# A change to a kernel

A Trainium2 kernel in raw Bass. Each change is traced through the code before it is run; then its result is given, and at the end why.

## The inputs

From the reference program:

~~~python
D_MODEL = 1024
BATCH = 1
SEQ = 512
DEPTH = 2
DEC_BATCH = 8
DEC_SEQ = 16
PAST_LEN = 1024
CHUNK = 64
A_HEADS = 16
A_HEAD_DIM = 64
A_WIDTH = A_HEADS * A_HEAD_DIM
A_DECAY_RANK = 64
A_ICLR_RANK = 64
A_GATE_RANK = 128
A_COLS = 3 * A_WIDTH + A_DECAY_RANK + A_ICLR_RANK + A_GATE_RANK
A_GN_EPS = 64e-5
B_HEADS = 4
B_KEY_DIM = 256
B_VAL_DIM = 512
B_QK_WIDTH = B_HEADS * B_KEY_DIM
B_V_WIDTH = B_HEADS * B_VAL_DIM
B_COLS = 2 * B_QK_WIDTH + 2 * B_V_WIDTH
GATE_COLS = 2 * D_MODEL
IN_COLS = A_COLS + B_COLS + GATE_COLS
FFN_HIDDEN = 4 * D_MODEL
ROPE_BASE = 10000.0
NORM_EPS = 1e-6
kernel_name = 'hybrid_rwkv7_retention_streaming_encoder_step'
_drawn_inputs = setup_inputs
def setup_inputs(seed: int = 0) -> dict:
    key = jax.random.key(seed)
    ks = jax.random.split(key, 32)
    f32 = jnp.float32
    def nrm(i, shape, scale):
        return jax.random.normal(ks[i], shape, f32) * scale
    return {
        'x_prompt': nrm(0, (BATCH, SEQ, D_MODEL), 1.0),
        'x_sample': nrm(1, (DEC_BATCH, DEC_SEQ, D_MODEL), 1.0),
        'state_shift': nrm(2, (DEPTH, DEC_BATCH, A_COLS), 1.0),
        'state_rwkv': nrm(3, (DEPTH, DEC_BATCH, A_HEADS, A_HEAD_DIM, A_HEAD_DIM), 0.3),
        'state_ret': nrm(4, (DEPTH, DEC_BATCH, B_HEADS, B_KEY_DIM, B_VAL_DIM), 0.3),
        'c_prompt': nrm(5, (BATCH, D_MODEL), 1.0),
        'c_sample': nrm(6, (DEC_BATCH, D_MODEL), 1.0),
        'ada_w': nrm(7, (DEPTH, D_MODEL, 6 * D_MODEL), 0.5 * D_MODEL ** -0.5),
        'ada_b': nrm(8, (DEPTH, 6 * D_MODEL), 0.02),
        'norm_pre': 1.0 + nrm(9, (DEPTH, 2, D_MODEL), 0.02),
        'norm_post': 1.0 + nrm(10, (DEPTH, 2, D_MODEL), 0.02),
        'w_in': nrm(11, (DEPTH, D_MODEL, IN_COLS), D_MODEL ** -0.5),
        'a_mu': jax.random.uniform(ks[12], (DEPTH, A_COLS), f32, 0.0, 1.0),
        'a_w0': jax.random.uniform(ks[13], (DEPTH, A_WIDTH), f32, -6.0, -1.0),
        'a_w2': nrm(14, (DEPTH, A_DECAY_RANK, A_WIDTH), 0.1),
        'a_a0': nrm(15, (DEPTH, A_WIDTH), 0.1),
        'a_a2': nrm(16, (DEPTH, A_ICLR_RANK, A_WIDTH), 0.5 * A_ICLR_RANK ** -0.5),
        'a_g2': nrm(17, (DEPTH, A_GATE_RANK, A_WIDTH), A_GATE_RANK ** -0.5),
        'a_kk': 0.85 + nrm(18, (DEPTH, A_WIDTH), 0.05),
        'a_ka': 1.0 + nrm(19, (DEPTH, A_WIDTH), 0.05),
        'a_rk': nrm(20, (DEPTH, A_HEADS, A_HEAD_DIM), 0.1),
        'a_ln_w': 1.0 + nrm(21, (DEPTH, A_WIDTH), 0.02),
        'a_ln_b': nrm(22, (DEPTH, A_WIDTH), 0.02),
        'w_branch_a': nrm(23, (DEPTH, A_WIDTH, D_MODEL), A_WIDTH ** -0.5),
        'w_branch_b': nrm(24, (DEPTH, B_V_WIDTH, D_MODEL), B_V_WIDTH ** -0.5),
        'w_out': nrm(25, (DEPTH, D_MODEL, D_MODEL), D_MODEL ** -0.5),
        'w_ffn_up': nrm(26, (DEPTH, D_MODEL, FFN_HIDDEN), D_MODEL ** -0.5),
        'w_ffn_down': nrm(27, (DEPTH, FFN_HIDDEN, D_MODEL), FFN_HIDDEN ** -0.5),
    }
def setup_inputs(seed=0):
    import zlib
    import numpy as np
    out = dict(_drawn_inputs(seed))
    spreads = {}
    factors = {'norm_post': 4.794, 'a_ln_w': 8.0, 'a_ln_b': 8.0}
    for name, (base, spread) in spreads.items():
        noise = np.random.default_rng([zlib.crc32(name.encode()), seed]).standard_normal(out[name].shape)
        drawn = base * np.exp(spread * noise) if base else spread * noise
        out[name] = __import__('jax').numpy.asarray(drawn.astype(out[name].dtype))
    for name, factor in factors.items():
        out[name] = (out[name] * factor).astype(out[name].dtype)
    return out
~~~

## The kernel

This version passes the check below. Parts that the changes do not touch are left out, as marked.

~~~python
import numpy as np
import concourse.bass as bass
from concourse import mybir
from contextlib import ExitStack
F32 = mybir.dt.float32
F32R = mybir.dt.float32r
ACT = mybir.ActivationFunctionType
ALU = mybir.AluOpType
D = 1024
DEPTH = 2
SEQ, DEC_B, DEC_T, PAST = 512, 8, 16, 1024
TOK = SEQ + DEC_B * DEC_T
HALF = TOK // 2
NBLK = TOK // 128
PB = SEQ // 128
KD = D // 128
# ... lines 17 to 26 left out
SCR = 20508
C_ID, C_BD, C_ONE = 0, 128, 256
# ... lines 29 to 81 left out
        g = 1.0 - 2.0 ** (-5.0 - h)
        d = np.arange(SEQ)[None, :] - i[:, None]
        k[:, K_MW + SEQ * h:K_MW + SEQ * (h + 1)] = np.where(d >= 0, g ** np.maximum(d, 0), 0) * scale
        d = i[None, :] - i[:, None]
        k[:, K_MS + 128 * h:K_MS + 128 * (h + 1)] = np.where((d >= 0) & same, g ** np.maximum(d, 0), 0) * scale
        k[:, K_QD + DEC_T * h:K_QD + DEC_T * (h + 1)] = g ** (np.arange(DEC_T) + 1.0)
        for b in range(PB):
            k[:, K_KP + PB * h + b] = g ** (SEQ - 1.0 - (128 * b + i)) * scale
        for e in range(2):
            k[:, K_KS + 2 * h + e] = np.where(i // DEC_T % 2 == e, g ** (DEC_T - 1.0 - i % DEC_T), 0) * scale
    return c, k
Z_ALL = 12 * RH
GATE0 = Z_ALL + 8
SPILLED = Z_ALL + 16
STORED = SPILLED - 2
FILLS = ["fa"] + [f"f{p}" for p in range(PAIRS)] + ["fz"]
OWN_TILES = dict(zip(FILLS, [3, 6] + [7] * (PAIRS - 2) + [10, 3]))
POINTS = {"in": 2, "v": 1, "s": 1, "y": 1, "x": 1, "t": 1, "z": 1, "lt": 0, "la": 2, "lb": 2, "lb6": 1, "uw": 1, "ca": 1, "cb": 1, "cb3": 3, "pre": 1, "pre1": 2, "pre2": 2, "post": 2, "end": 99}
def filler(l, name):
    g = number_jobs()[0][l, name]
    first = sum(OWN_TILES[n] for n in FILLS[:FILLS.index(name)])
    out = [("own", first + i) for i in range(OWN_TILES[name])]
    if name[1].isdigit() and int(name[1]) < PAIRS - 1:
        out[1:1] = [("rkv", i) for i in range(3)]
    return [(g + i, *o) for i, o in enumerate(out)]
def jobs_of_layer():
    jobs = [("lora", 2, 8, "a"), ("rkv0", 3, 8, "a")]
    jobs += [(n, OWN_TILES[n] + 3 * (n[1].isdigit() and int(n[1]) < PAIRS - 1), 8, "a") for n in FILLS]
    jobs.append(("ba", 8, 8, "v"))
    for h in range(RH):
        jobs.append((f"bb{h}", 8, 4, "v"))
    jobs.append(("out", 8, 8, "v"))
    for f in range(8):
        jobs.append((f"up{f}", 4, 8, "a"))
        jobs.append((f"down{f}", 8, 4, "v"))
    return jobs
def number_jobs():
    start, freed_by, kt = {}, [], []
    for l in range(DEPTH):
        for name, n, k, by in jobs_of_layer():
            start[l, name] = len(freed_by)
            freed_by += [by] * n
            kt += [k] * n
    return start, freed_by, kt
def rw_groups(lv):
    return (0, 1, 2) if lv < S_LEVELS else (0, 1)
def group_blocks(g):
    return range(4 * g, min(4 * g + 4, 2 * NBLK))
TURNS = (("v", 4), ("v", 0), ("v", 1), ("v", 2), ("v", 3), ("k", 4, 0), ("k", 1, 2), ("k", 3))
STEPS = [(b, k) for b in (0, 1, 4, 5) for k in range(2)]
LEVEL_GROUPS = [f"{lv}.{g}" for lv in range(1, LEVELS) for g in rw_groups(lv)]
STAGES = {
    "pe_tr": [f"{w}{b}" for b in range(NBLK) for w in "ts"],
    "pe_in": ["z", "lt0", "lt1", "lt2"] + [f"{w}{lv}.{g}" for lv in range(1, LEVELS) for w in "TX" for g in rw_groups(lv)] + ["uw"],
    "pe_gn": ["gn1", "rows", "over", "gate"],
    "pe_pr": ["wi0", "wi1", "ss", "kb", "bs"],
    "pe_ch": ["new0", "sT", "u1", "new1", "su", "u2", "us", "new2", "u3", "new3", "y", "snew", "spo", "sout"],
    "ve_tr": [n for b in range(NBLK) for n in [f"s{2 * b}", f"s{2 * b + 1}"] + [f"e{b // 2}"] * (b % 2 or b == PB)],
    "ve_in": ["x0.0", "x0.1", "x0.2"] + [f"T{n}" for n in LEVEL_GROUPS],
    "ve_gn": ["yc", "var", "gr", "gm", "ya"],
    "ve_pr": ["sk", "kr", "rk", "kb", "bo", "ea", "ab"],
    "ve_ch": ["u0", "ss1", "u1", "ss2", "u2", "u4", "ss3", "um", "u3", "ss4", "snew"],
    "ac_tr": [f"t{b}" for b in range(NBLK)],
    "ac_in": ["z"] + [f"X{n}" for n in LEVEL_GROUPS] + ["uw"],
    "ac_gn": ["sq", "sd"],
    "ac_pr": ["sig0", "sig1", "sq", "nr", "ea", "exp"],
    "ac_ch": ["sT", "su", "y", "spo", "sout"],
    "pe_rt": [f"a{i}" for i in range(8)] + ["st0", "s0", "s1", "st1", "s2", "s3", "st2", "s4", "y0", "st3", "y1", "st4", "y2", "x0", "y3",
                                           "st5", "x1", "st6", "x2", "st7", "ys", "x3", "sp0", "rs", "sp1", "xs"],
    "ve_rt": ["ks", "st0", "p0", "p1", "st1", "p2", "p3", "st2", "p4", "st3", "r0", "r1", "st4", "r2", "m0", "r3", "st5", "m1", "lo0",
              "st6", "m2", "lo1", "st7", "m3", "lo2", "r4", "lo3", "m4", "lo4"],
    "ac_rt": [f"a{i}" for i in range(8)] + ["sd0", "sd1", "e0", "sd2", "e1", "sd3", "e2", "e3", "hi0", "hi1", "hi2", "sq4", "sd4", "e4", "sp0",
                                            "hi3", "sp1", "hi4"],
    "ve_ro": ["rope"],
}
ADA_N = 256
ADA_LAYER = 6 * D // ADA_N
ADA_FIRST = 2 * D // ADA_N
ADA_OUT = (0, 0, 2, 2, 2, 2, 2, 2)
ADA_POST, ADA_PRE = 4, 1
# ... lines 162 to 167 stand in the diff
    return [f"{name}.{i}" for i in range(8)]
def pre_marks(tag):
    out = []
    for j in range(5):
        out += [f"hx{tag}.{j}"] * (j < 4) + [f"h{tag}.{j - 1}"] * (j > 0)
    return out
def count_marks(head, tail):
    out = []
    for l in range(DEPTH):
        out += [(l, n) for n in head(l)]
        out += [(l, n) for n in tail(l)]
    assert len(set(out)) == len(out)
    return {k: n + 1 for n, k in enumerate(out)}
def marks_pe():
    return count_marks(lambda l: (["par", "ct"] + [f"x{b}" for b in range(NBLK)]) * (l == 0) + ["n0", "n0b"],
                       lambda l: ["mix", "mixb", "nsh", "n1", "n1b"] + ["next"] * (l < DEPTH - 1) + ["ffn", "ffnb"] + four("o") * (l == DEPTH - 1))
def marks_ve():
    return count_marks(lambda l: ["q0", "var0", "rs0"] + pre_marks("0") + ["lora"],
                       lambda l: ["mg0", "mg1", "ms0", "mg2", "ms1", "mg3", "ms2", "ms3", "qm", "varm", "rsm"] + four("xm") + ["x1", "q1", "var1", "rs1"] + pre_marks("1") + ["mod2"] * (l == 0) + ["qf", "varf", "rsf"] + four("xf") + ["x2"])
def marks_ac():
    return count_marks(lambda l: (["silu", "par", "ct"] + [f"x{b}" for b in range(NBLK)] + four("sq0") + ["sd0", "mod"] if l == 0 else four("sq0") + ["sd0"]) + four("hi0") + ["lora"],
                       lambda l: ["mh0", "mh1", "mh2", "mh3"] + eight("sqm") + ["mod1"] * (l == 0) + ["sdm", "nsh"] + four("sq1") + ["sd1"] + four("hi1") + ["mod2"] * (l == 0) + ["next"] * (l < DEPTH - 1) + eight("sqf") + ["sdf"] + ["modn"] * (l < DEPTH - 1) + four("o") * (l == DEPTH - 1))
def build(nc, io, outs, scratch):
    START, FREED_BY, KT = number_jobs()
    TILES = len(FREED_BY)
    PEV, VEV, ACV = marks_pe(), marks_ve(), marks_ac()
    def freed(g, by):
        return FREED_BY[:g].count(by)
    with ExitStack() as ctx:
        def sb(name, cols, dt=F32):
            return ctx.enter_context(nc.sbuf_tensor(name, [128, cols], dt))
        def sem(name):
            return ctx.enter_context(nc.semaphore(name))
        h_hi, h_lo = sb("h_hi", KD * TOK, F32R), sb("h_lo", KD * TOK, F32R)
        r_hi, r_lo = sb("r_hi", 4 * TOK, F32R), sb("r_lo", 4 * TOK, F32R)
        w_raw, w_hi, w_lo = sb("w_raw", 2 * D), sb("w_hi", 2 * D, F32R), sb("w_lo", 2 * D, F32R)
        c1 = sb("c1", NC1)
        par = sb("par", 162)
        mod = sb("mod", 48 * NSTREAM)
        mulp = sb("mulp", 4 * 8 * NSTREAM)
        nsh = sb("nsh", A_T * NSTREAM)
        psh = sb("psh", A_T * DEC_B)
        lw = sb("lw", 2 * D)
        acc = sb("acc", KD * TOK)
        ct = sb("ct", 8 * 32)
        scr = sb("scr", SCR)
        ps = ctx.enter_context(nc.psum_tensor("ps", [128, 8, 512], F32))
        def tiles(buf, n=TOK):
            return buf[:].rearrange("p (t n) -> p t n", n=n)
        H = (tiles(h_hi), tiles(h_lo))
        R = (tiles(r_hi), tiles(r_lo))
        WR, WH, WL = (b[:].rearrange("p (s k n) -> p s k n", s=2, n=128) for b in (w_raw, w_hi, w_lo))
        ACC = tiles(acc)
        ident, bones, ones = c1[:, C_ID:C_ID + 128], c1[:, C_BD:C_BD + 128], c1[:, C_ONE:C_ONE + 128]
        MOD = mod[:].rearrange("p (t s) -> p t s", s=NSTREAM)
        MUL = mulp[:].rearrange("p (w t s) -> p w t s", w=4, s=NSTREAM)
        NSH = nsh[:].rearrange("p (t s) -> p t s", s=NSTREAM)
        PSH = psh[:].rearrange("p (t s) -> p t s", s=DEC_B)
        P_ADA, P_PRE, P_POST, P_MU = 0, 48, 64, 80
        P_W0, P_A0, P_KK, P_KA, P_RK, P_LW, P_LB = (106 + 8 * i for i in range(7))
        def cut(at, cols, n=None):
            v = scr[:, at:at + cols]
            return (v.rearrange("p (t n) -> p t n", n=n) if n else v), at + cols
        X, at = cut(0, KD * TOK, TOK)
        S1, at = cut(at, KD * TOK, TOK)
        XR, at2 = cut(at, NBLK * D, D)
        TM, at3 = cut(at, 2 * TOK, TOK)
        FT, at3 = cut(at3, 2 * TOK, TOK)
        RS, at3 = cut(at3, TOK)
        RT = RS[:, 0:2 * NBLK].rearrange("p (b q) -> p b q", q=2)
        at4 = 2 * KD * TOK + 8192
        PR, at4 = cut(at4, 256)
        CR, at4 = cut(at4, D)
        SH2, at4 = cut(at4, 2 * 128, 128)
        CT = ct[:].rearrange("p (k n) -> p k n", n=32)
        AWS, at4 = cut(2 * KD * TOK + 3200, 2 * KD * ADA_N, KD * ADA_N)
        NSR, at4 = cut(at4, 7 * 128)
        TM0, _ = cut(2 * KD * TOK, KD * ADA_N)
        assert at4 <= 2 * KD * TOK + 8192
        ROW, _ = cut(SCR - 2 * ADA_N, 2 * ADA_N, ADA_N)
# ... lines 248 to 292 left out
        ZT, _ = cut(SCR - 2 * TOK, 2 * TOK, TOK)
# ... lines 294 to 312 left out
        H_MW, H_MS, H_QD, H_KP, H_KS = (C2[:, 2 * TOK + a:2 * TOK + a + n] for a, _, n in HEAD_CONSTS)
        cosT, sinT = C2[:, 0:TOK], C2[:, TOK:2 * TOK]
        MS, _ = cut(2 * KD * TOK, KD * TOK, TOK)
        G1, _ = cut(KD * TOK, KD * TOK, TOK)
# ... lines 317 to 319 left out
        ve_order, ac_order = sem("ve_order"), sem("ac_order")
# ... lines 321 to 330 left out
        ada_used, ada_row, ada_turned = sem("ada_used"), sem("ada_row"), sem("ada_turned")
# ... lines 332 to 348 left out
        def two_banks(b):
            return ps[:, b:b + 2, 0:HALF]
# ... lines 351 to 357 left out
        def weight_of(l, name, i):
            if name == "lora":
# ... lines 360 to 366 left out
            if name in FILLS:
                _, kind, i = filler(l, name)[i]
# ... lines 369 to 381 left out
        def job_tiles(eng, l, name, tile, peel=0):
            g0 = START[l, name]
            n = dict((j[0], j[1]) for j in jobs_of_layer())[name]
            if n < 8 or name in FILLS or name == "ba":
                for i in range(n):
                    tile(g0 + i, i, (g0 + i) % 2)
                return
            for i in range(peel):
                tile(g0 + i, i, (g0 + i) % 2)
            with eng.Fori(peel // 2, n // 2) as turn:
                for s in range(2):
                    tile(turn * 2 + (g0 + s), turn * 2 + s, (g0 + s) % 2)
# ... lines 394 to 396 left out
        def part_of(l, name, emit, each=1):
            tiles_, units = units_in(name)
            at_ = [0]
            def point(where):
                count = POINTS[where if where in POINTS else where.rstrip("0123456789")] * each
                for _ in range(min(count, tiles_ * units - at_[0])):
# ... lines 403 to 416 left out
        def _(sp):
# ... lines 418 to 442 left out
            for l in range(DEPTH):
                if l == 0:
                    for n in range(ADA_FIRST):
                        if n == 4:
                            load_tile(l, "lora")
# ... lines 448 to 451 left out
                for name, *_ in jobs_of_layer()[l == 0:]:
                    load_tile(l, name)
        @block.gpsimd
        def _(po):
# ... lines 456 to 547 left out
                            wait_stage(po, "ac_rt", n, "sp1")
                        po.dma_start(outs[4][l, 0, h, 128 * k:128 * k + 128], YT[:, 2 if k == 0 else 0]).then_inc(kp_out, 16)
                    if h < RH - 1:
                        state(h + 1, 2)
                        wait_stage(po, "ve_rt", n, "lo4")
                        gates(h + 1)
                wait_stage(po, "ve_rt", RH * l + RH - 1, "lo4")
                po.wait_ge(kp_out, 32 * RH * (l + 1))
                for i in range(3):
                    po.wait_ge(sr_out[i], 16 * ((32 * (l + 1) - i + 2) // 3))
                po.wait_ge(m_out, 16 * (l + 1))
                for t in range(KD):
                    if t >= 3:
                        po.wait_ge(psum_read_v, freed(START[l, f"bb{RH - 1}"] + t - 2, "v"))
                    po.dma_start(G1[:, t], scratch["z"][Z_ALL + t]).then_inc(m_in[t], 16)
                    po.dma_start(MS[:, t], scratch["m"][:, t]).then_inc(m_in[t], 16)
                wait_mark(po, "ve", l, "mg3")
                po.dma_start(X, scratch["x"]).then_inc(x_back, 16)
                if l == 0:
                    for m in range(ADA_FIRST, ADA_AHEAD + 2):
                        ada_load(m)
                if l == 0:
                    for m in range(ADA_AHEAD + 2, ADA_AHEAD + ADA_POST + 2):
                        ada_load(m)
                wait_mark(po, "ac", l, "nsh")
                for g in range(4):
                    n = min(7, A_T - 7 * g) * 128
                    po.dma_start(outs[2][l][:, 896 * g:896 * g + n], NSR[32 * g:32 * g + 1, 0:n]).then_inc(sh_out, 16)
                    po.dma_start(outs[5][l][:, 896 * g:896 * g + n], NSR[32 * g + 1:32 * g + NSTREAM, 0:n]).then_inc(sh_out, 16)
                if l == 0:
                    for m in range(ADA_AHEAD + ADA_POST + 2, 2 * ADA_LAYER):
                        ada_load(m)
            for j in range(4):
                wait_mark(po, "ac", DEPTH - 1, f"o.{j}")
                cols = slice(256 * j, 256 * j + 256)
                po.dma_start(outs[0][0].rearrange("(b p) n -> p b n", p=128)[:, :, cols], XR[:, 0:PB, cols]).then_inc(y_out, 16)
                po.dma_start(outs[1].rearrange("b t n -> (b t) n")[:, cols], XR[:, PB, cols]).then_inc(y_out, 16)
            po.wait_ge(y_out, 16 * 8)
            po.wait_ge(sh_out, 128 * DEPTH)
        @block.tensor
        def _(pe):
            mark_n = [0]
            def mark(ins, *key):
                mark_n[0] += 1
                assert PEV[key] == mark_n[0], (key, mark_n)
                ins.then_inc(pe_mark, 1)
            def mm(out, lhsT, rhs, start=True, stop=True):
                return pe.matmul(out, lhsT, rhs, start=start, stop=stop, skip_group_check=True)
            def tr(out, in_):
                n = in_.shape[0]
                return pe.transpose(out, in_, c1[0:n, C_ID:C_ID + n])
            def psum_clear(g):
                pe.wait_ge(psum_read_a, freed(g, "a"))
                if freed(g, "v"):
                    pe.wait_ge(psum_read_v, freed(g, "v"))
            def operand_of(name, k, part):
                in_r = k < 4 if name == "ba" else int(name[2:]) % 2 if name[:2] == "bb" else name[:2] == "do"
                return (R if in_r else H)[part][:, k]
            ada_n, to_turn = [0], []
            def ada_turn():
                m = to_turn.pop()
                pe.wait_ge(ada_row, m + 1)
                for j in range(2):
                    t = 2 * (m % ADA_LAYER) + j
                    last = mm(ps[:, turned_bank(m), NSTREAM * t:NSTREAM * t + NSTREAM], ROW[:, m % 2, 128 * j:128 * j + 128], c1[:, C_SEL:C_SEL + NSTREAM])
                last.then_inc(ada_turned, 1)
            def ada(count):
                for m in range(ada_n[0], ada_n[0] + count):
                    if m < ADA_FIRST:
                        pe.wait_ge(ada_first[m], 16)
                    else:
                        pe.wait_ge(ada_in[m % 2], 16 * ((m - ADA_FIRST) // 2 + 1))
                    if m >= 2:
                        pe.wait_ge(ada_row, m - 1)
                    w = ada_tile(m)
                    for k in range(KD):
                        g = 32 * (k % 4)
                        last = mm(ps[g:g + 32, 4 + m % 2, 0:ADA_N], CT[:, k], w[:, k], k < 4, k >= 4)
                    last.then_inc(ada_used, 1)
                    if to_turn:
# ... lines 628 to 633 stand in the diff
                by = FREED_BY[g0]
                def operand(k, part):
                    return operand_of(name, k, part)
                behind = name in ("rkv0", "out") or name[:2] in ("bb", "do") or (name[:2] == "up" and name != "up0")
                if not behind or parts:
                    psum_clear(g0)
                def step(s, k):
                    for n_, (w, x) in enumerate(((WH, operand(k, 0)), (WH, operand(k, 1)), (WL, operand(k, 0)))):
                        for hf in range(2):
                            last = mm(ps[:, 2 * s + hf, 0:HALF], w[:, s, k], x[:, HALF * hf:HALF * hf + HALF],
                                      start=(k == 0 and n_ == 0), stop=(k == kt - 1 and n_ == 2))
                    return last
                def high_step(s, k):
                    for w in (WH, WL):
                        for hf in range(2):
                            mm(ps[:, 2 * s + hf, 0:HALF], w[:, s, k], operand(k, 0)[:, HALF * hf:HALF * hf + HALF], k == 0 and w is WH, False)
                def low_step(s, k):
                    for hf in range(2):
                        last = mm(ps[:, 2 * s + hf, 0:HALF], WH[:, s, k], operand(k, 1)[:, HALF * hf:HALF * hf + HALF], False, k == kt - 1)
                    return last
                if parts and name[:2] == "bb":
                    pe.wait_ge(lo_done, g0 + 2)
                    for hf, part in enumerate(parts):
                        wait_stage(pe, "ve_rt", *part)
                        for t in range(2):
                            s = (g0 + t) % 2
                            for k in range(kt):
                                for n_, (w, x) in enumerate(((WH, 0), (WH, 1), (WL, 0))):
                                    last = mm(ps[:, 2 * s + hf, 0:HALF], w[:, s, k], operand(k, x)[:, HALF * hf:HALF * hf + HALF],
                                              start=(k == 0 and n_ == 0), stop=(k == kt - 1 and n_ == 2))
                            if hf == 1:
                                last.then_inc(mm_done, 1)
# ... lines 666 to 671 stand in the diff
                                high_step((g0 + t) % 2, k)
                        wait_mark(pe, "ve", *part)
                        for t in range(2):
                            for k in (2 * j, 2 * j + 1):
                                last = low_step((g0 + t) % 2, k)
                            if j == len(parts) - 1:
                                last.then_inc(mm_done, 1)
                def tile(g, i, s):
                    if parts and isinstance(i, int) and i < 2:
                        return
                    pe.wait_ge(lo_done, g + 1)
                    if not isinstance(i, int) or i >= 2:
                        pe.wait_ge(psum_read_a if by == "a" else psum_read_v, i + (freed(g0, by) - 1))
                    elif behind:
                        psum_clear(g - 1)
                    for k in range(kt):
                        if name[:2] == "do" and isinstance(i, int) and i == 0:
                            pe.wait_ge(tmp_used, 32 * l + 4 * int(name[-1]) + k + 1)
                        last = step(s, k)
                    last.then_inc(mm_done, 1)
                if beside:
                    for i in range(8):
                        tile(g0 + i, i, (g0 + i) % 2)
                        beside(i)
                else:
                    job_tiles(pe, l, name, tile, 2)
            def channel_sums(mat, src, n, bank):
                for hf in range(2):
                    for i in range(n):
                        last = mm(ps[:, bank + hf, 0:HALF], mat, src[:, i, HALF * hf:HALF * hf + HALF], i == 0, i == n - 1)
                return last
            stage_n = {n: 0 for n in STAGES}
            def done(ins, stage, n, name):
                stage_n[stage] += 1
                assert stage_value(stage, n, name) == stage_n[stage], (stage, n, name)
                ins.then_inc(stage_sem[stage], 1)
            def head_sums(src):
                for b in range(NBLK):
                    last = mm(token_rows[:, b], src[:, block_of(b)], c1[:, C_HM:C_HM + 2])
                return last
            def over_channels(rows):
                for b in range(NBLK):
                    last = tr(five_blocks(5)[:, block_of(b)], rows[:, block_of(b)])
                return last
            def units_of(l, name, each=1):
                g0, units = START[l, name], units_in(name)[1]
                def unit(i, q):
                    g = g0 + i
                    if q == 0:
                        pe.wait_ge(lo_done, g + 1)
                        psum_clear(g)
                    for k in (2 * q, 2 * q + 1):
                        if i == 0 and name == "ba":
                            pe.wait_ge(ya_lo, PAIRS * l + max(4, k + 1))
                        for n_, (w, part) in enumerate(((WH, 0), (WH, 1), (WL, 0))):
                            for hf in range(2):
                                last = mm(ps[:, hf, 0:HALF], w[:, g % 2, k], operand_of(name, k, part)[:, HALF * hf:HALF * hf + HALF],
                                          start=(k == 0 and n_ == 0), stop=(q == units - 1 and k == 2 * q + 1 and n_ == 2))
                    if q == units - 1:
                        last.then_inc(mm_done, 1)
                return part_of(l, name, unit, each)
            def prepare(l, p):
                n, ch = PAIRS * l + p, block_of(p)
                lora2 = lambda bank, q, hf: mm(ps[:, bank, 0:HALF], lw[half(q), ch], ZL[half(q), 0, HALF * hf:HALF * hf + HALF])
                if p:
                    wait_stage(pe, "ac_in", n - 1, "z")
                if p >= 2:
                    wait_stage(pe, "ve_gn", n - 2, "ya")
                lora2(5, 0, 0)
                done(lora2(6, 1, 0), "pe_pr", n, "wi0")
                yield
                wait_stage(pe, "ac_pr", n, "sig0")
                lora2(7, 0, 1)
                done(lora2(5, 1, 1), "pe_pr", n, "wi1")
                yield
                wait_stage(pe, "ac_pr", n, "sq")
                done(head_sums(t1), "pe_pr", n, "ss")
                yield
                yield
                wait_stage(pe, "ve_pr", n, "kr")
# ... lines 752 to 754 left out
                done(channel_sums(bones, t1[:, None, :], 1, 5), "pe_pr", n, "bs")
                yield
            def group_norm(l, p):
# ... lines 758 to 762 left out
                done(channel_sums(bones, yb[:, None, :], 1, 5), "pe_gn", n, "gn1")
# ... lines 764 to 774 left out
                for hf in range(2):
                    last = mm(ps[:, 5 + hf, 0:HALF], lw[:, D + 128 * p:D + 128 * p + 128], ZL[:, 1, HALF * hf:HALF * hf + HALF])
# ... lines 777 to 780 left out
            def beside_of(l, p):
                if p:
                    yield from group_norm(l, p - 1)
                else:
                    for _ in range(8):
# ... lines 786 to 788 left out
            def rwkv(l, p):
# ... lines 790 to 823 left out
                for g in range(3):
                    W("ve_tr", f"e{g}")
                    for m in group_blocks(g):
                        for d in range(2):
                            last = mm(ps[half(d), 2 + g, 64 * (m % 4):64 * (m % 4) + 64], LTI[half(d), m, half(d)], ident[half(d), half(d)])
# ... lines 829 to 876 left out
                for c in range(PB):
                    if c:
# ... lines 879 to 882 left out
                        if c == 2:
                            W("ac_ch", "su")
                            for q in range(2):
                                last = mm(ps[:, 2 + q, 64 * PB:64 * PB + 64], SU[half(q), :], ident[half(q), half(q)], False, True)
# ... lines 887 to 934 left out
                for _ in side:
# ... lines 936 to 1108 left out
            for l in range(DEPTH):
# ... lines 1110 to 1131 left out
                gemm(l, "lora", [(l, f"h0.{j}") for j in range(4)])
                gemm(l, "rkv0")
                wait_mark(pe, "ac", l, "lora")
                pe.wait_ge(lw_in, 48 * (l + 1))
                point = units_of(l, "fa")
                for i, _ in enumerate(prepare(l, 0)):
# ... lines 1138 to 1142 left out
                for _ in group_norm(l, PAIRS - 1):
# ... lines 1144 to 1153 left out
                for t in range(A_T):
                    g, j = 32 * (t // 7), t % 7
                    last = mm(ps[g:g + NSTREAM, 2 + j // 4, 128 * (j % 4):128 * (j % 4) + 128], NSH[:, t], ident)
# ... lines 1157 to 1185 left out
        def _(ac):
# ... lines 1187 to 1201 left out
            def ada_rows(count):
                for m in range(ada_n[0], ada_n[0] + count):
# ... lines 1204 to 1208 left out
                ada_n[0] += count
# ... lines 1210 to 1214 left out
            def gemm(l, name, beside=None):
                g0, n, kt = START[l, name], *next((j[1], j[2]) for j in jobs_of_layer() if j[0] == name)
                t0 = 32 * l + (4 * int(name[2:]) if name[:2] == "up" else 0)
                def tile(g, i, s):
                    par_ = i % 2 if isinstance(i, int) else (s - g0) % 2
                    if FREED_BY[g0] == "a":
                        ac.wait_ge(mm_done, g + 1)
                        src = two_banks(2 * s)
                        if name == "lora":
# ... lines 1224 to 1233 left out
            def job_tail(l, name, tile, beside):
                g0 = START[l, name]
# ... lines 1236 to 1238 left out
                if beside:
                    for i in range(8):
                        both(g0 + i, i, (g0 + i) % 2)
# ... lines 1242 to 1251 left out
            def job_tiles_ve(eng, l, name, tile):
                g0 = START[l, name]
                n, kt = next((j[1], j[2]) for j in jobs_of_layer() if j[0] == name)
                if n != 8:
                    for i in range(n):
                        tile(g0 + i, i, (g0 + i) % 2)
                    return
                cur_kt[0] = kt
                for i in range(2):
                    tile(g0 + i, i, (g0 + i) % 2)
                with eng.Fori(1, n // 2 - 1) as turn:
                    for s in range(2):
                        tile(turn * 2 + (g0 + s), turn * 2 + s, (g0 + s) % 2)
                for i in range(n - 2, n):
                    tile(g0 + i, i, (g0 + i) % 2)
# ... lines 1267 to 1318 left out
            def high_parts_of(l, name, each):
                g0, units = START[l, name], units_in(name)[1]
                def beside(i, q):
                    if q == units - 1:
                        split_next(g0 + i, (g0 + i) % 2)
                return part_of(l, name, beside, each)
            def prepare(l, p):
                n = PAIRS * l + p
                col = lambda c: par[:, c + p:c + p + 1]
                lo_, hi_ = slice(0, HALF), slice(HALF, TOK)
                wait_stage(ac, "pe_pr", n, "wi0")
                do(lam[:, lo_], ps[:, 5, 0:HALF], ACT.Sigmoid, bias=col(P_W0))
                do(ic[:, lo_], ps[:, 6, 0:HALF], ACT.Sigmoid, bias=col(P_A0))
# ... lines 1332 to 1334 left out
                do(lam[:, hi_], ps[:, 7, 0:HALF], ACT.Sigmoid, bias=col(P_W0))
                do(ic[:, hi_], ps[:, 5, 0:HALF], ACT.Sigmoid, bias=col(P_A0))
# ... lines 1337 to 1376 left out
            def beside_of(l, p):
                if p:
                    yield from group_norm(l, p - 1)
                else:
                    for _ in range(8):
# ... lines 1382 to 1384 left out
            def rwkv(l, p):
# ... lines 1386 to 1451 left out
                for _ in side:
# ... lines 1453 to 1570 left out
            for l in range(DEPTH):
# ... lines 1572 to 1597 left out
                high_part(l, "0", START[l, "lora"])
                ac.wait_ge(x_out, 16 * (l + 1))
                wait_mark(ac, "ve", l, "h0.3")
                gemm(l, "lora")
                wait_mark(ac, "ve", l, "lora")
                do(ZL[0:64, 0], ZL[0:64, 0], ACT.Tanh)
                do(ZL[:, 1], ZL[:, 1], ACT.Sigmoid)
                mark(l, "lora")
# ... lines 1606 to 1608 left out
                for i, _ in enumerate(prepare(l, 0)):
# ... lines 1610 to 1614 left out
                for _ in group_norm(l, PAIRS - 1):
# ... lines 1616 to 1644 left out
                high_part(l, "1", START[l, "up0"])
# ... lines 1646 to 1672 left out
        def _(ve):
# ... lines 1674 to 1696 left out
            def gemm(l, name, beside=None):
                g0 = START[l, name]
                n, kt = next((j[1], j[2]) for j in jobs_of_layer() if j[0] == name)
                up0 = 32 * l + (4 * int(name[2:]) if name[:2] == "up" else 0)
                ga0 = freed(g0, "a")
                def tile(g, i, s):
                    par_ = i % 2 if isinstance(i, int) else (s - g0) % 2
                    src = two_banks(2 * s)
                    if name[:2] in ("bb", "ou", "do"):
# ... lines 1706 to 1709 left out
                        else:
                            ve.wait_ge(psum_read_v, i + (freed(g0, "v") - 7))
                            ve.tensor_tensor(dst, src, dst, ADD).then_inc(psum_read_v, 1)
                    elif name[:2] == "up":
# ... lines 1714 to 1716 left out
                        ve.wait_ge(up_sq, i + (up0 + 1))
# ... lines 1718 to 1723 left out
                if n != 8 or beside:
                    for i in range(n):
                        both(g0 + i, i, (g0 + i) % 2)
                    return
                cur_kt[0] = kt
                for i in range(2):
                    both(g0 + i, i, (g0 + i) % 2)
                with ve.Fori(1, n // 2 - 1) as turn:
                    for s in range(2):
                        both(turn * 2 + (g0 + s), turn * 2 + s, (g0 + s) % 2)
                for i in range(n - 2, n):
                    both(g0 + i, i, (g0 + i) % 2)
# ... lines 1736 to 1921 left out
            def beside_of(l, p):
                if p:
                    yield from group_norm(l, p - 1)
                else:
                    for _ in range(8):
# ... lines 1927 to 1929 left out
            def rwkv(l, p):
# ... lines 1931 to 1934 left out
                for b in range(NBLK):
# ... lines 1936 to 1943 left out
                    if b % 2 or b == PB:
                        g = b // 2
                        ms = slice(4 * g, 2 * b + 2)
                        tt(LTI[:, ms], LTI[:, ms], ident[:, None, :].to_broadcast([128, 2 * b + 2 - 4 * g, 128]), ADD)
# ... lines 1948 to 2013 left out
                for _ in side:
# ... lines 2015 to 2021 left out
            def rope(l, h):
# ... lines 2023 to 2025 left out
                for j in (0, 2):
                    for hf in range(2):
                        sl = slice(HALF * hf, HALF * hf + HALF)
# ... lines 2029 to 2046 left out
            def sums_of(l, name, each):
                g0, units = START[l, name], units_in(name)[1]
                def beside(i, q):
                    g = g0 + i
# ... lines 2051 to 2053 left out
                    if q == units - 1:
# ... lines 2055 to 2065 left out
                        else:
                            ve.wait_ge(psum_read_v, i + (freed(g0, "v") - 7))
# ... lines 2068 to 2070 left out
            def retention(l, h, own_turning):
# ... lines 2072 to 2106 left out
                for i in range(8):
# ... lines 2108 to 2112 left out
                    if i == 3:
                        point("in")
                        for _ in own_turning:
# ... lines 2116 to 2175 left out
                for _ in turning:
# ... lines 2177 to 2179 left out
            for l in range(DEPTH):
# ... lines 2181 to 2195 left out
                gemm(l, "lora")
# ... lines 2197 to 2199 left out
                mark(l, "lora")
                gemm(l, "rkv0")
                point = low_parts_of(l, "fa")
                for i, _ in enumerate(prepare(l, 0)):
# ... lines 2204 to 2209 left out
                for _ in group_norm(l, PAIRS - 1):
# ... lines 2211 to 2219 left out
                for _ in range(2):
# ... lines 2221 to 2284 left out
~~~

## The check

Each version is built for the chip and then run in the instruction-level simulator with its race detector on. The run must end, and the outputs must be finite and agree with the reference within bounds. A version can fail by a data race, a semaphore race, a deadlock, NaN or inf, wrong values, a read of memory that it has not written, or a refusal by the build. The simulator fills memory that was never written with NaN and refuses most reads of bytes that still belong to an earlier tile. The race detector takes semaphore waits and drains, with what follows from them, as order. Queue order serves between TensorE's matmuls and transposes, except in the row-tile case below; on another engine it does not order a compute instruction's write after an earlier compute instruction's read, whatever the distance. It also counts as data races, when nothing orders them, two engines on one PSUM bank and 32-partition quadrant, reads included; two matmuls from different row tiles of one tiling mode into one bank and quadrant; and two Pool instructions in which different Q7 cores both read or both write the same 16 partitions, the cores being counted from each operand's start partition. A wait on an engine's compute instruction covers its earlier compute instructions. Most reads of SBUF or PSUM bytes last written under another tensor's name are refused, padding included.

## Change 1, to the kernel above

~~~diff
--- before.py
+++ after.py
@@ -162,6 +162,7 @@
 ADA_UP, ADA_DOWN = (0, 2, 2, 2, 2, 2, 2, 2), (0, 2, 2, 1, 1, 1, 1, 1)
 ADA_AHEAD = ADA_FIRST + sum(ADA_OUT)
 assert ADA_AHEAD + ADA_POST + ADA_PRE + sum(ADA_UP + ADA_DOWN) == 2 * ADA_LAYER
+AWAKE = {"lora": (20, 14), "out": (20, 20), "up0": (10, 14)}
 def four(name):
     return [f"{name}.{j}" for j in range(4)]
 def eight(name):
@@ -628,6 +629,9 @@
                         ada_turn()
                     to_turn.append(m)
                 ada_n[0] += count
+            def keep_awake(g, count, fresh):
+                for _ in range(count):
+                    mm(ps[:, 2 * (g % 2), HALF:HALF + 64], bones, ident[:, 0:64], fresh, fresh)
             def gemm(l, name, parts=(), beside=None):
                 g0 = START[l, name]
                 kt = dict((j[0], j[2]) for j in jobs_of_layer())[name]
@@ -666,6 +670,7 @@
                 elif parts:
                     pe.wait_ge(lo_done, g0 + 2)
                     for j, part in enumerate(parts):
+                        keep_awake(g0, AWAKE[name][l] if j == 0 else 8 if j == 1 else 0, j == 0)
                         wait_mark(pe, "ac", part[0], part[1].replace("ms", "mh").replace("h0.", "hi0.").replace("h1.", "hi1."))
                         for t in range(2):
                             for k in (2 * j, 2 * j + 1):
~~~

### Trace

1. The diff, in order.
   - Hunk 1 adds the table `AWAKE`, which holds counts for `lora`, `out` and `up0`, one entry per layer.
   - Hunk 2 adds `keep_awake(g, count, fresh)`. It issues plain F32 matmuls with `bones` and `ident[:, 0:64]`, written to bank 2*(g % 2), columns HALF to HALF+64. It has no wait and no increment.
   - Hunk 3 calls it ahead of `wait_mark(pe, "ac", ...)`: at j = 0 with the table count and fresh True, at j = 1 with 8 and fresh False, otherwise with 0.

2. Is the call indexed legally? The branch is `elif parts`, reached after `if parts and name[:2] == "bb"`. The printed `lora` call has four parts, `h0.0` to `h0.3`. The `ms` and `h1.` replacements fit `out` and `up0`, the other two keys. `AWAKE[name][l]` has entries for l = 0 and 1. At j = 2 and 3 the count is 0.

3. Shapes. TOK = 512 + 128 = 640 and HALF = 320, so the output is fp32 columns 320 to 383 of a 512-column bank. `bones` is [128,128] and `ident[:, 0:64]` is [128,64], both F32 in SBUF. The output is [128,64] F32 in PSUM. K and M are full, so there is a single row tile. GEMM results use `ps[:, 2 * s + hf, 0:HALF]`, and `two_banks` reads 0:320, so no column overlaps.

4. Which bank is it? With eight pairs the fill tiles are 3 + 6 + 42 + 10 + 3 = 64 own plus 21 rkv, making 85. `ba` starts at 2 + 3 + 85 = 90, `bb0` at 98, `out` at 130 and `up0` at 138. One layer has 138 + 96 = 234 tiles, so layer 1 starts at 234, 364 and 372. Every g0 is even, so all the additions write bank 0.

5. Does fresh True destroy a sum? The Trainium skill's PSUM page says `first_mm` clears the bits of the whole bank over the written quadrants. At j = 0 no GEMM sum is open. The following `high_step` at k = 0 with `WH` has start True itself, so it clears and overwrites columns 0:320. Nothing is lost.

6. Does j = 1 destroy one? Tile g0 then has k = 0 and 1 partly summed in banks 0 and 1. Fresh is False, so no bits are cleared. The bits of columns 320:384 were cleared by the start of `high_step`. The first of the eight overwrites there and the next seven add finite constants. The bits of columns 0:320 stay set, so `high_step` at k = 2 still accumulates. `stop` False does not matter: that page says `last_mm` has no effect, and `mm` passes `skip_group_check=True`.

7. Is another engine still in bank 0 at j = 0? The old first write came after the `hi0.0`, `mh0` or `hi1.0` mark; the new one comes before it. `if not behind or parts: psum_clear(g0)` runs for all three names. For `out` it waits for every "a" and "v" release before tile 130, including bb3's readers. For `up0` it covers all of `out`, and for layer 1 `lora` all of down7. Earlier GEMM evacuations are therefore closed.

8. Statistics and transposes. On ACT the `x` copies, squares and `sd0` precede VectorE's `rs0`, whose rows `n0b` evidently consumes. Any read of first-stage sums therefore lies behind PE's later stage. The broadcast rows may still be read by VectorE during `hx`. `pre_marks` gives hx.0, hx.1, h.0, hx.2, h.1, and the old kernel already writes banks 0 to 3 after `hi.0`, beside hx.2. A broadcast in bank 0 read there would have collided before. Its bank and any early copy to `RS` are in lines left out.

9. Does the shift transpose collide? It writes `ps[g:g+NSTREAM, 2 + j // 4, ...]`, banks 2 and 3. The additions write bank 0 only, so its ACT reader cannot meet them.

10. Ada. Products go to bank 4 + m % 2, turned rows to `turned_bank(m)`, whose definition is left out. ACT's `mod` read comes after `sd0`, so the first `lora` relies on that bank not being 0. Ada work beside `out`, whose tiles alternate over banks 0 to 3, points to a bank outside those four, without proving it for the first m.

11. Are `bones` bytes written? They are columns 128 to 255 of `c1`, whose `ident` columns 0 to 127 PE already uses in its transposes. The load and its wait are not printed; nothing shown splits them or rewrites `c1`.

12. Liveness and counts. No semaphore is touched, and `mm_done` still sits on the last `low_step`. TensorE matmuls finish in program order per the Trainium skill's TensorE page, so that increment also covers the additions before ACT or VectorE reads bank 0.

13. Forecast: a pass. The riskiest access is the unguarded bank 0 write at j = 0 before the mark; `psum_clear(g0)` closes it for GEMM readers, and the marks chain for most statistics. The residual risk is an unseen early PSUM reader in bank 0, which would be a data race.

Verdict before the run: it passes the check (chance of passing: 83 in 100).

### Result

The version passed the check.

## Why change 1 passed

A near version failed with a data race:

~~~text
PsumBankConflict: PSUM bank conflict (core 0): Activation READ(ps) and the earlier PE WRITE(ps) both use PSUM bank 6, partitions 0-31, and nothing orders them: the earlier instruction is PE instruction #152 and engine Activation is only synchronized with PE instructions through #142.
Prior Instruction I-2643 :  PE Matmult out=[dt.float32@ps_set+3504:[[4096, 128], [1, 64]]] in=[dt.float32@c1_set:[[2126, 128], [1, 64]], dt.float32@c1_set+128:[[2126, 128], [1, 128]]] start_tensor_calc=True stop_tensor_calc=True tile_size=(128, 128) tile_position=(0, 0) 
[cut]
~~~

From that version to this one:

~~~diff
--- before.py
+++ after.py
@@ -630,7 +630,7 @@
                     to_turn.append(m)
                 ada_n[0] += count
-            def keep_awake(count):
+            def keep_awake(g, count, fresh):
                 for _ in range(count):
-                    mm(ps[:, 6, 432:496], bones, ident[:, 0:64])
+                    mm(ps[:, 2 * (g % 2), HALF:HALF + 64], bones, ident[:, 0:64], fresh, fresh)
             def gemm(l, name, parts=(), beside=None):
                 g0 = START[l, name]
@@ -671,5 +671,5 @@
                     pe.wait_ge(lo_done, g0 + 2)
                     for j, part in enumerate(parts):
-                        keep_awake(AWAKE[name][l] if j == 0 else 8 if j == 1 else 0)
+                        keep_awake(g0, AWAKE[name][l] if j == 0 else 8 if j == 1 else 0, j == 0)
                         wait_mark(pe, "ac", part[0], part[1].replace("ms", "mh").replace("h0.", "hi0.").replace("h1.", "hi1."))
                         for t in range(2):
~~~

The added matmuls are issued before `wait_mark(pe, "ac", ...)`, so that mark cannot protect their bank. They write `2 * (g % 2)`, which is bank 0 because every g0 here (0, 130, 138, 234, 364, 372) is even. Bank 0 belongs to the GEMM that follows, and `psum_clear(g0)` has already waited for the earlier GEMM evacuations. In the first `lora` that wait is for zero, so safety from earlier statistics readers rests on code left out.

The near version wrote `ps[:, 6, 432:496]`. Its message shows a PE write at offset 3504 = 6 * 512 + 432 and an Activation read of bank 6 that nothing orders. Different columns do not help: by the message and the Trainium skill's PSUM page, the conflict is per bank and quadrant. The reading instruction is cut off. It is likely early layer 0 work on statistics or on ada, which `psum_clear` does not cover.

Moving into bank 0 brings a second risk, the sum left open at j = 1. The argument `j == 0` makes those eight matmuls run with start False, so columns 0:320 keep their written bits. Columns 320:384 lie outside `two_banks`, so what they hold is never evacuated. A fresh start at j = 1 would make later steps overwrite the partial sum (from the PSUM page, not run).

On a chip. No chip run of this version is shown, and a pass in the simulator leaves that open.

The trace in hindsight. The forecast was right. Steps 6 and 7 decided it: the flags keep the open sum, and `psum_clear(g0)` closes the earlier GEMM readers. The recount gives 85 fill tiles, starts 90, 98, 130, 138 and 234, and even g0 throughout. Steps 8, 10 and 11 rested on left-out lines: the bank of the broadcast rows, `turned_bank` and the load of `c1`. For the first `lora` step 7 closes nothing, since g0 = 0 makes its wait empty; step 8 carries that case by inference. The pass settles these doubts for the simulator: no unordered reader of bank 0 was reported, and `bones` was readable. The near run shows that such an early reader does exist on bank 6, the kind of risk step 13 named.

To carry over. When filler matmuls are placed ahead of a wait, check every reader of the whole PSUM bank they touch, whatever the columns, against the waits already passed. If they share a bank and quadrant with an open accumulation, check that they do not set the start flag.
